# A change to a kernel

A Trainium2 kernel in Tile. Each change is traced through the code before it is run; then its result is given, and at the end why.

## The inputs

From the reference program:

~~~python
D_MODEL = 1024
BATCH = 1
SEQ = 128
DEPTH = 2
DEC_BATCH = 1
DEC_SEQ = 512
PAST_LEN = 128
GRID_W = 64
CHUNK = 128
Q_BLOCK = 128
A_WIDTH = D_MODEL // 2
A_GROUPS = 4
A_GC = A_WIDTH // A_GROUPS
HEAD_DIM = 64
N_Q = (D_MODEL // 2) // HEAD_DIM
N_KV = N_Q // 4
GQA = N_Q // N_KV
Q_W = N_Q * HEAD_DIM
KV_W = N_KV * HEAD_DIM
ROPE_THETA = 10000.0
C_HEAD = 64
C_WIDTH = D_MODEL // 2
C_HEADS = C_WIDTH // C_HEAD
DECAY_LORA = 64
AAA_LORA = 64
GATE_LORA = 128
N_DIR = 2
RWKV_FEAT = 3 * C_WIDTH + DECAY_LORA + AAA_LORA
GN_EPS = 64e-5
N_BRANCH = 3
D_FF = 4 * D_MODEL
ALPHA = (2 * DEPTH) ** 0.25
BETA = (8 * DEPTH) ** -0.25
IN_SIZES = (A_WIDTH, A_WIDTH, Q_W, KV_W, KV_W, 3 * C_WIDTH, N_DIR * (DECAY_LORA + AAA_LORA), GATE_LORA, N_BRANCH * D_MODEL)
IN_COLS = A_WIDTH * 2 + Q_W + 2 * KV_W + 3 * C_WIDTH + N_DIR * (DECAY_LORA + AAA_LORA) + GATE_LORA + N_BRANCH * D_MODEL
kernel_name = 'hybrid_diffusion_gmlp_gqa_rwkv7_step'
_first_inputs = setup_inputs
~~~

The reference program's inputs, by name, type and shape:

~~~text
x_prompt: float32 [1, 128, 1024]
x_sample: float32 [1, 512, 1024]
cache_k: float32 [1, 2, 128, 2, 64]
cache_v: float32 [1, 2, 128, 2, 64]
state_wkv: float32 [1, 2, 2, 8, 64, 64]
c: float32 [1, 1024]
c_ctx: float32 [1024]
w_ada: float32 [2, 1024, 6144]
b_ada: float32 [2, 6144]
w_in: float32 [2, 1024, 6784]
sgu_ln_g: float32 [2, 512]
sgu_ln_b: float32 [2, 512]
sgu_w: float32 [2, 4, 128, 128]
sgu_b: float32 [2, 4, 128]
q_norm: float32 [2, 64]
k_norm: float32 [2, 64]
rwkv_mu: float32 [2, 2, 1664]
rwkv_w0: float32 [2, 2, 512]
rwkv_w2: float32 [2, 2, 64, 512]
rwkv_a0: float32 [2, 2, 512]
rwkv_a2: float32 [2, 2, 64, 512]
rwkv_k_k: float32 [2, 512]
rwkv_k_a: float32 [2, 512]
rwkv_r_k: float32 [2, 8, 64]
rwkv_g2: float32 [2, 128, 512]
rwkv_lnx_g: float32 [2, 512]
rwkv_lnx_b: float32 [2, 512]
w_branch: float32 [2, 3, 512, 1024]
w_out: float32 [2, 1024, 1024]
ln1_g: float32 [2, 1024]
ln1_b: float32 [2, 1024]
w_up: float32 [2, 1024, 4096]
w_down: float32 [2, 4096, 1024]
ln2_g: float32 [2, 1024]
ln2_b: float32 [2, 1024]
~~~

## The kernel

This version passes the check below. Parts that the changes do not touch are left out, as marked.

~~~python
import math
from contextlib import ExitStack
from itertools import chain
import numpy as np
import concourse.bass as bass
import concourse.tile as tile
from concourse import mybir
from concourse._compat import with_exitstack
F32 = mybir.dt.float32
F32R = mybir.dt.float32r
AF = mybir.ActivationFunctionType
ALU = mybir.AluOpType
AX = mybir.AxisListType
D = 1024
DEPTH = 2
NP, NS = 128, 512
NTOK = NP + NS
NT = NTOK // 128
HALF = NTOK // 2
KT = D // 128
ALPHA = (2 * DEPTH) ** 0.25
KAPPA = 0.5 * math.exp(-0.5)
NCH = NTOK // 64
NI = 2 * NCH
CG = 11
MARKS = []
POOLT = (1, 3, 5, 7)
LASTP = (0, 1, 2)
FILL, NG, OUTER = 1, 24, True
TCARGS = dict(schedule_with_timeline_sim=True)
K13 = ["e0", "e1", "e2", "e3", "e4", "w", "w", "Ld", "ec", "bon", "bon", "Y0", "Y1"]
RAWB, WB = 3, 3
class Two(list):
    both = None
class Net:
    def __init__(self, ctx, tc, a, outs, depth):
        self.tc, self.nc, self.a, self.outs, self.depth = tc, tc.nc, a, outs, depth
        P = lambda **k: ctx.enter_context(tc.tile_pool(**k))
        self.const = P(name="const", bufs=1)
        self.lay = P(name="lay", bufs=2)
        self.hp_ = P(name="hp", bufs=4)
        self.w = P(name="w", bufs=2)
        self.big = P(name="big", bufs=2)
        self.kp = P(name="kp", bufs=1)
        self.sm = P(name="sm", bufs=2)
        self.dram = P(name="dram", bufs=1, space=bass.MemoryType.DRAM)
        self.psA = P(name="psA", bufs=1, space=bass.MemoryType.PSUM)
        self.psD = P(name="psD", bufs=1, space=bass.MemoryType.PSUM)
        self.psS = P(name="psS", bufs=1, space=bass.MemoryType.PSUM)
        self.psB = P(name="psB", bufs=2, space=bass.MemoryType.PSUM)
        self.five = self.D
        self.n = self.turn = 0
    def nm(self, s):
        self.n += 1
        return f"{s}{self.n}"
    def K(self, tag, dt=F32, n=640):
        return self.kp.tile([128, n], dt, tag=tag, name=self.nm(tag), bufs=2 if tag in ("w", "bon", "f", "P", "Q") else 1,
                            padded_shape=[128, 650])
    def even16(self):
        k = [self.K(t, F32R) for t in K13]
        r = self.rav([128, 3, NTOK], F32R)
        return k[:9] + [r[:, 0], r[:, 1], r[:, 2]] + k[9:]
    def odd16(self):
        slots = [self.L([128, 6, NTOK], F32R), self.L([128, 6, NTOK], F32R), self.rav([128, 3, NTOK], F32R)]
        return [s[:, i, :] for s in slots for i in range(s.shape[1])] + [self.big1("R1", [128, NTOK], F32R)]
    def rav(self, shape, dt=F32):
        return self.big.tile(shape, dt, tag="RAV", name=self.nm("RAV"))
    def A(self, s="pa", which=None):
        if which is None:
            self.turn = which = 1 - self.turn
        if which:
            t = self.A1(s)
            ps = Two([t[:, 0], t[:, 1]])
            ps.both = t[:, :, 0:HALF]
            return ps
        return Two([self.psA.tile([128, 512], F32, tag=f"A0{h}", name=self.nm(s)) for h in "ab"])
    def A1(self, s):
        return self.psA.tile([128, 2, 512], F32, tag="A1", name=self.nm(s))
    def D(self, s="pd"):
        return self.psD.tile([128, 512], F32, tag="D", name=self.nm(s))
    def Sp(self, s="ps"):
        return self.psS.tile([128, 512], F32, tag="S", name=self.nm(s))
    def B(self, s="pb"):
        return self.psB.tile([128, 512], F32, tag="B", name=self.nm(s))
    def S(self, shape, s="s", dt=F32, bufs=None):
        return self.sm.tile(shape, dt, tag=s, name=self.nm(s), **({"bufs": bufs} if bufs else {}))
    def L(self, shape, dt=F32):
        return self.big.tile(shape, dt, tag="L", name=self.nm("L"), padded_shape=None)
    def big1(self, tag, shape, dt=F32):
        return self.big.tile(shape, dt, tag=tag, name=self.nm(tag), bufs=1)
    def mark(self, label):
        MARKS.append((int(self.nc.cur_bb.bb.instructions[-1].name[2:]), label))
    def load(self, out, in_):
        self.nc.sync.dma_start(out=out, in_=in_)
    def wsplit(self, src, extra=False):
        return [self.whalf(src[:, 512 * i:512 * i + 512], extra) for i in range(2)]
    def whalf(self, src, extra=False):
        nc = self.nc
        raw = self.w.tile([128, 512], F32, tag="raw", name=self.nm("raw"), bufs=RAWB)
        self.load(raw, src)
        if extra:
            hi, lo = self.K("P", F32R)[:, 0:512], self.K("Q", F32R)[:, 0:512]
        else:
            hi = self.w.tile([128, 512], F32R, tag="hi", name=self.nm("hi"), bufs=WB)
            lo = self.w.tile([128, 512], F32R, tag="lo", name=self.nm("lo"), bufs=WB)
        self.split(raw, hi, lo)
        return hi, lo
    def mm_fm(self, ps, wb, xs, halves=(0, 1)):
        nc = self.nc
        n = len(xs)
        if len(halves) > 1 and ps.both is None and OUTER:
            for h in halves:
                self.mm_fm(ps, wb, xs, (h,))
            return
        for k, (xh, xl) in enumerate(xs):
            hi, lo = wb[k // 4]
            c = slice(128 * (k % 4), 128 * (k % 4) + 128)
            for p, (w, x) in enumerate(((hi, xh), (hi, xl), (lo, xh))):
                for h in halves:
                    nc.tensor.matmul(ps[h][:, 0:HALF], w[:, c], x[:, HALF * h:HALF * h + HALF],
                                     start=(k == 0 and p == 0), stop=(k == n - 1 and p == 2))
    def fm_blocks(self, srcs, xs, first2=False, pre=None):
        for i, src in enumerate(srcs):
            if first2 and i == 1:
                yield pend
                continue
            wb, ps = pre[0] if pre and i == 0 else self.wsplit(src), self.A("fm")
            if first2 and i == 0:
                wb2, pend = pre[1] if pre else self.wsplit(srcs[1], True), self.A("fm")
                for h in range(2):
                    self.mm_fm(ps, wb, xs, (h,))
# ... lines 132 to 134 left out
            yield ps
    def tm_out(self, by_token=False):
        if by_token:
            banks = self.A("tm") + [self.five("tm")] + self.A("tm")
            return [banks[i][:, 0:256] for i in (0, 1, 3, 4, 2)]
        a, b = self.A("tm"), self.five("tm")
        return [a[t % 2][:, 256 * (t // 2):256 * (t // 2) + 256] for t in range(4)] + [b[:, 0:256]]
    def wtm(self, src, extra=False):
        return [b for kh in range(2) for b in self.wsplit(src[kh].rearrange("p k c -> p (k c)"), extra and kh == 1)]
    def mm_tm(self, out, wbs, xs, by_token=False):
        nc = self.nc
        n = len(xs)
        order = [(k, t) for t in range(NT) for k in range(n)] if by_token else [(k, t) for k in range(n) for t in range(NT)]
        for k, t in order:
# ... lines 149 to 152 left out
            alone = by_token or t == 4
            for p, (x, w) in enumerate(((xh, hi), (xh, lo), (xl, hi))):
                nc.tensor.matmul(out[t], x[:, ts], w[:, c], start=(k == 0 and p == 0 and (alone or t < 2)),
                                 stop=(k == n - 1 and p == 2 and (alone or t > 1)))
    def ev(self, ps, t):
        if ps.both is not None:
            return [(t[:, 0:NTOK].rearrange("p (h n) -> p h n", h=2), ps.both)]
        return [(t[:, HALF * h:HALF * h + HALF], ps[h][:, 0:HALF]) for h in range(2)]
    def split(self, x, hi, lo):
        self.nc.scalar.activation(hi, x, AF.Copy)
        self.nc.vector.tensor_sub(lo, x, hi.bitcast(F32))
    def consts(self):
        nc, a = self.nc, self.a
        c = self.c = {}
        cT = self.const.tile([128, KT, 2], F32, name="cT")
        self.load(cT, a["cT"])
        sg = self.const.tile([128, KT, 2], F32, name="c_sg")
        nc.scalar.activation(sg, cT, AF.Tanh, scale=0.5)
        nc.vector.tensor_scalar(sg, sg, 0.5, 0.5, ALU.mult, ALU.add)
        nc.vector.tensor_mul(sg, sg, cT)
        c["silu"] = sg
        c["neghalf"] = self.const.tile([128, 16], F32, name="neghalf")
        nc.gpsimd.memset(c["neghalf"], -0.5)
    def consts2(self, names):
        nc, a, c = self.nc, self.a, self.c
        for name in names:
            narrow = name in ("maskf", "maskr", "E")
            t = self.K("P") if narrow else self.const.tile(list(a[name].shape), F32, name=f"c_{name}")
            if narrow:
                n = math.prod(a[name].shape[1:])
                t = t[0:a[name].shape[0], 0:n]
                self.load(t, a[name].rearrange("p a b -> p (a b)") if name == "E" else a[name])
                c[name] = self.const.tile(list(a[name].shape), mybir.dt.bfloat16, name=f"c_{name}")
                nc.gpsimd.tensor_copy(c[name].rearrange("p a b -> p (a b)") if name == "E" else c[name], t)
            else:
                self.load(t, a[name])
                c[name] = t
        if "E" in names:
            c["scanf"] = self.const.tile([128, NTOK], mybir.dt.bfloat16, name="scanf")
            nc.gpsimd.memset(c["scanf"], 1.0)
            nc.gpsimd.memset(c["scanf"][:, ::64], 0.0)
    def rstd(self, out, var, eps, n, scale=1.0):
        nc = self.nc
        nc.gpsimd.tensor_scalar(out, var, scale, eps, ALU.mult, ALU.add)
        nc.gpsimd.tensor_tensor(out=out, in0=out, in1=self.c["neghalf"][:, 0:n], op=ALU.pow)
    def ada_block(self, l, cb, on_pe=False, tags=("P",)):
        nc, a = self.nc, self.a
        j, half = cb // 2, cb % 2
        cs = self.c["silu"]
        rows = j in (2, 5)
        if on_pe:
            ps = self.D("ada")
        else:
            acc = self.big.tile([128, 2, 512], F32, tag="ab", name=self.nm("acc"))
        for k in range(KT):
            if k:
                yield
            self.mark(f"ada{l}")
            if tags is None:
                w = self.w.tile([128, 512], F32, tag="raw", name=self.nm("aw"), bufs=RAWB)
            else:
                w = self.K(tags[k % len(tags)])[:, 0:512]
            self.load(w, a["wada"][l, cb, k])
            if on_pe and rows:
                nc.tensor.matmul(ps[0:2, :], cs[:, k, :], w, start=(k == 0), stop=(k == KT - 1))
            elif on_pe:
                for t in range(4):
                    nc.tensor.matmul(ps[:, 128 * t + 2 * k:128 * t + 2 * k + 2], w[:, 128 * t:128 * t + 128], cs[:, k, :], start=True, stop=True)
            else:
                for s in range(2):
                    if k == 0:
                        nc.vector.tensor_scalar(acc[:, s], w, cs[:, k, s:s + 1], None, ALU.mult)
                    else:
                        nc.vector.scalar_tensor_tensor(acc[:, s], w, cs[:, k, s:s + 1], acc[:, s], ALU.mult, ALU.add)
        if rows:
            dst = self.grow[l][0 if j == 2 else 1][:, 512 * half:512 * half + 512]
            rt = "f" if tags is None else "Q"
            b, row = self.K("P" if rt == "Q" else "f"), self.K(rt)
            self.load(b[0:2, 0:512], a["bada_r"][l:l + 1, 512 * cb:512 * cb + 512].to_broadcast([2, 512]))
            if on_pe:
                nc.vector.tensor_add(row[0:2, 0:512], ps[0:2, :], b[0:2, 0:512])
                self.load(dst, row[0:2, 0:512])
                return
            for s in range(2):
                ps = self.D("ada")
                nc.tensor.matmul(ps[0:1, :], self.c["blk1"][:, 128:129], acc[:, s], start=True, stop=True)
                nc.vector.tensor_add(row[0:1, 0:512], ps[0:1, :], b[0:1, 0:512])
                self.load(dst[s:s + 1], row[0:1, 0:512])
                row = self.K(rt)
            return
        m = self.lc[l][f"mod{j}"]
        bb = self.lc[l]["bada"][:, 4 * cb:4 * cb + 4].unsqueeze(2).to_broadcast([128, 4, 2])
        if on_pe:
            red = self.S([128, 4, 2], "ared")
            nc.vector.tensor_reduce(red, ps.rearrange("p (t x) -> p t x", t=4)[:, :, 0:16].rearrange("p t (k s) -> p t s k", s=2), AX.X, ALU.add)
            src = red
        else:
            ps = self.D("ada")
            for t in range(4):
                for s in range(2):
                    nc.tensor.matmul(ps[:, 2 * t + s:2 * t + s + 1], acc[:, s, 128 * t:128 * t + 128],
                                     self.c["blk1"][:, 128:129], start=True, stop=True)
            src = ps[:, 0:8].rearrange("p (t s) -> p t s", s=2)
        nc.vector.tensor_tensor(out=m[:, 4 * half:4 * half + 4, :], in0=src, in1=bb, op=ALU.add)
    def layer_params(self, l):
        nc, a = self.nc, self.a
        c = {}
        self.lc[l] = c
        def new(shape, s):
            return self.lay.tile(shape, F32, tag=s, name=self.nm(s))
        for j in (0, 1, 3, 4):
            c[f"mod{j}"] = new([128, KT, 2], f"mod{j}")
        c["bada"] = new([128, 48], "bada")
        self.load(c["bada"], a["bada_f"][l])
        pp = new([128, a["pp"].shape[2]], "pp")
        self.load(pp, a["pp"][l])
        o = 0
        for name, n in PP:
            c[name] = pp[:, o:o + n]
            o += n
        c["omu"] = new([128, 26], "omu")
        nc.gpsimd.tensor_scalar(c["omu"], c["mu"], -1.0, 1.0, ALU.mult, ALU.add)
        for src, dst, m, b in (("w0", "w0h", 0.5, 0.0), ("a0", "a0h", 0.5, 0.0), ("k_k", "nkk", -1.0, 0.0),
                               ("k_k", "hkk", 0.5, 0.0), ("k_a", "hka", 0.5, 0.0), ("k_a", "oka", -0.5, 1.0)):
            c[dst] = new([128, c[src].shape[1]], dst)
            nc.gpsimd.tensor_scalar(c[dst], c[src], m, b, ALU.mult, ALU.add)
    def scale_bias(self, l, sh, sc, g=None, b=None):
        nc, c = self.nc, self.lc[l]
        scale, bias = self.S([128, KT, 2], "hsc", bufs=2), self.S([128, KT, 2], "hbi", bufs=2)
        nc.vector.tensor_scalar(scale, c[f"mod{sc}"], 1.0, None, ALU.add)
        if True:
            gb = lambda t: t.unsqueeze(2).to_broadcast([128, KT, 2])
            nc.vector.tensor_tensor(out=bias, in0=scale, in1=gb(b), op=ALU.mult)
            nc.vector.tensor_add(bias, bias, c[f"mod{sh}"])
            nc.vector.tensor_tensor(out=scale, in0=scale, in1=gb(g), op=ALU.mult)
        return scale, bias
    def h4(self):
        return self.hp_.tile([128, 4, NTOK], F32R, tag="h", name=self.nm("h"))
    def new_hT(self):
        g = [(self.h4(), self.h4()) for _ in range(2)]
        return g, [(g[k // 4][0][:, k % 4, :], g[k // 4][1][:, k % 4, :]) for k in range(KT)]
    def put_hT(self, hT, t, xt, sb, groups=(0, 1)):
        nc = self.nc
        scale, bias = sb
        s = 0 if t == 0 else 1
        ts = slice(128 * t, 128 * t + 128)
        for g in groups:
            hi, lo = hT[0][g]
            ps = self.B("tr")
            for q in range(4):
                k = 4 * g + q
                nc.tensor.transpose(ps[:, 128 * q:128 * q + 128], xt[:, 128 * k:128 * k + 128], self.c["ident"])
            f = self.K("f")[:, 0:512].rearrange("p (q n) -> p q n", q=4)
            for q in range(4):
                k = 4 * g + q
                pq, sc, bi = ps[:, 128 * q:128 * q + 128], scale[:, k, s:s + 1], bias[:, k, s:s + 1]
                if q < 2:
                    nc.scalar.activation(f[:, q], pq, AF.Identity, bias=bi, scale=sc)
                else:
                    nc.vector.tensor_scalar(f[:, q], pq, sc, bi, ALU.mult, ALU.add)
            nc.scalar.activation(hi[:, :, ts], f, AF.Copy)
            nc.vector.tensor_sub(lo[:, :, ts], f, hi[:, :, ts].bitcast(F32))
    def attn_proj(self, l, hT):
        self.mark(f"aprj{l}")
        nc, a, c = self.nc, self.a, self.c
        cs = [self.K("P"), self.K("P")]
        for i, n in enumerate(("cos", "sin")):
            self.load(cs[i][:, 0:320], a[n].rearrange("p t d -> p (t d)"))
        cos, sin = (x[:, 0:320].rearrange("p (t d) -> p t d", t=NT) for x in cs)
        def tables(name):
            g = self.S([128, 64], name, bufs=1)
# ... lines 324 to 335 left out
        for blk in range(3):
# ... lines 337 to 343 left out
            for t in range(NT):
# ... lines 345 to 350 left out
                rs = self.S([128, 4], "rs")
                nc.vector.tensor_reduce(rs[:, 0:n], q3, AX.X, ALU.add)
                self.rstd(rs[:, 0:n], rs[:, 0:n], 1e-6, n, 1.0 / 64)
                nc.vector.tensor_tensor(out=s3, in0=p3, in1=rs[:, 0:n].unsqueeze(2).to_broadcast([128, n, 64]), op=ALU.mult)
# ... lines 355 to 361 left out
                for h in range(2):
                    nc.vector.tensor_tensor(out=r5[:, :, :, h, :], in0=s5[:, :, :, 1 - h, :],
                                            in1=g5[:, :, h, :].unsqueeze(1).to_broadcast([128, n, 2, 16]), op=ALU.mult)
                if blk == 0 and t == 0:
                    self.load(self.outs["new_k"][0, l].rearrange("n h d -> n (h d)"), buf[:, 0:128])
                    self.load(self.outs["new_v"][0, l].rearrange("n h d -> n (h d)"), buf[:, 512:640])
# ... lines 368 to 373 left out
    def attn_core(self, l):
        nc, a, c = self.nc, self.a, self.c
        for g in range(2):
            self.mark(f"att{l}")
            kk = self.big1("F6", [128, 2, 768], F32R)
            kh, kl = kk[:, 0], kk[:, 1]
            V = self.big1("V", [128, 6, 64])
# ... lines 381 to 393 left out
            for t in range(NT):
                nc.tensor.transpose(ps[:, t // 4, 128 * (t % 4):128 * (t % 4) + 128], kt[:, 128 * t:128 * t + 128], c["ident"])
            for o, n, pv in ((0, 128, ps[:, 0, 0:128]), (256, 384, ps[:, 0, 128:512]), (640, 128, ps[:, 1, 0:128])):
                nc.scalar.activation(kh[:, o:o + n], pv, AF.Copy)
                nc.vector.tensor_sub(kl[:, o:o + n], pv, kh[:, o:o + n].bitcast(F32))
            for t in range(NT):
# ... lines 400 to 405 left out
                for h in range(4):
                    nc.tensor.transpose(ps[:, 0, 128 * h:128 * h + 128], qt[:, 128 * h:128 * h + 128], c["ident"])
                qs = self.big1("qs", [128, 4, 128], F32R)
                p3 = ps[:, 0].rearrange("p (h n) -> p h n", h=4)
                nc.scalar.activation(qs, p3, AF.Copy)
# ... lines 411 to 413 left out
                for h in range(4):
# ... lines 415 to 420 left out
                    for p, kw in enumerate((kh, kl)):
                        for c0, k0, w in ks:
                            nc.tensor.matmul(sc[:, c0:c0 + w], qs[:, h, :], kw[:, k0:k0 + w], start=(p == 0), stop=(p == 1))
                    mx = self.S([128, 1], "mx", bufs=4)
                    nc.vector.tensor_reduce(mx, view, AX.X, ALU.max)
                    nc.vector.tensor_scalar(mx, mx, -0.125, None, ALU.mult)
                    pt = self.K("P")
                    nc.scalar.activation(pt[:, 0:n], view, AF.Exp, bias=mx, scale=0.125, accum_out=sm[:, h:h + 1])
                    PT = self.K("Q")[:, 0:640].rearrange("p (k n) -> p k n", k=5)
                    n0 = min(nk, 3)
                    for k in range(nk):
                        dst = sc[:, 640 + 128 * k:768 + 128 * k] if k < 3 else o[:, 256 + 128 * (k - 3):384 + 128 * (k - 3)]
                        nc.tensor.transpose(dst, pt[:, 128 * k:128 * k + 128], c["ident"])
                    nc.scalar.activation(PT[:, 0:n0, :], sc[:, 640:640 + 128 * n0].rearrange("p (k n) -> p k n", k=n0), AF.Copy)
                    if nk == 5:
                        nc.scalar.activation(PT[:, 3:5, :], o[:, 256:512].rearrange("p (k n) -> p k n", k=2), AF.Copy)
                    for k in range(nk):
                        nc.tensor.matmul(o[:, 64 * h:64 * h + 64], PT[:, k, :], V[:, k + 1 if t else 0, :], start=(k == 0), stop=(k == nk - 1))
                nc.vector.reciprocal(sm, sm)
                ob = self.K("Q")
                nc.vector.tensor_tensor(out=ob[:, 0:256].rearrange("p (h d) -> p h d", h=4), in0=o[:, 0:256].rearrange("p (h d) -> p h d", h=4),
                                        in1=sm.unsqueeze(2).to_broadcast([128, 4, 64]), op=ALU.mult)
                for e in range(2):
                    nc.tensor.transpose(o[:, 256 + 128 * e:384 + 128 * e], ob[:, 128 * e:128 * e + 128], c["ident"])
                nc.scalar.activation(ob[:, 256:512], o[:, 256:512], AF.Copy)
                self.load(self.br[l][1][2 * g:2 * g + 2, :, 128 * t:128 * t + 128].rearrange("e p n -> p e n"),
                          ob[:, 256:512].rearrange("p (e n) -> p e n", e=2))
    def gmlp(self, l, hT):
        self.mark(f"gmlp{l}")
        nc, a, c = self.nc, self.a, self.c
        rows, ws = self.big1("F6", [128, 3, 512]), self.big1("qs", [128, 512])
        for i, n in enumerate(("sgu_ln_g", "sgu_ln_b")):
            self.load(rows[:, i], a[n][l:l + 1].to_broadcast([128, 512]))
        self.load(rows[:, 2], a["sgu_b"][l:l + 1].rearrange("o g n -> o (g n)").to_broadcast([128, 512]))
        self.load(ws.rearrange("p (g n) -> p g n", g=4), a["sguT"][l])
        for cb in range(2):
            wbs = self.wtm(a["win_t"][l, cb])
            out = self.tm_out()
            self.mm_tm(out, wbs, hT)
            for t in range(0, NT, 2):
                n = min(2, NT - t)
                v = self.K("f")[:, 0:256 * n].rearrange("p (t n) -> p t n", t=n)
                for i in range(n):
                    nc.scalar.activation(v[:, i], out[t + i], AF.Copy)
                self.load(self.vd[l][t:t + n, :, 256 * cb:256 * cb + 256].rearrange("t p n -> p t n"), v)
            yield
            self.mark(f"gmlp{l}")
        sT = [self.K("P"), self.K("P"), self.K("Q"), self.K("Q")]
        for t in range(NT):
# ... lines 470 to 472 left out
            nc.scalar.activation(v, v, AF.Identity, bias=nm, scale=rs)
            nc.gpsimd.tensor_tensor(out=v, in0=v, in1=rows[:, 0], op=ALU.mult)
            nc.gpsimd.tensor_tensor(out=v, in0=v, in1=rows[:, 1], op=ALU.add)
            ps = self.D("sg")
            for g in range(4):
                gs = slice(128 * g, 128 * g + 128)
                nc.tensor.matmul(ps[:, gs], v[:, gs], ws[:, gs], start=True, stop=True)
            for g in range(4):
                gs = slice(128 * g, 128 * g + 128)
                nc.vector.tensor_tensor(out=sT[g][:, 128 * t:128 * t + 128], in0=ps[:, gs], in1=rows[:, 2, gs], op=ALU.add)
        for i in range(4):
            wb = self.wsplit(a["win_f"][l, 15 + i].rearrange("p k c -> p (k c)"))
            ps = self.A("uA")
            self.mm_fm(ps, wb, hT)
# ... lines 487 to 491 left out
    def ln_stats(self, x, nch, eps):
        nc = self.nc
        st = self.S([128, 2, 6], "bn")
        n = x.shape[1] // nch
        for i in range(nch):
            nc.vector.bn_stats(st[:, i, :], x[:, n * i:n * i + n])
        mv = self.S([128, 2], "mv")
        nc.vector.bn_aggr(mv, st[:, 0:nch, :].rearrange("p a b -> p (a b)"))
        rs, nm = self.S([128, 1], "rsd"), self.S([128, 1], "nmr")
        self.rstd(rs, mv[:, 1:2], eps, 1)
        nc.vector.scalar_tensor_tensor(nm, mv[:, 0:1], -1.0, rs, ALU.mult, ALU.mult)
        return rs, nm
    def pad_evac(self, raw, ps):
        nc = self.nc
        nc.gpsimd.memset(raw[:, 0:1], 0.0)
        nc.gpsimd.memset(raw[:, 129:130], 0.0)
        nc.gpsimd.memset(raw[:, 642:643], 0.0)
        nc.scalar.activation(raw[:, 1:129], ps[0][:, 0:128], AF.Copy)
        nc.scalar.activation(raw[:, 130:322], ps[0][:, 128:320], AF.Copy)
        nc.scalar.activation(raw[:, 322:642], ps[1][:, 0:320], AF.Copy)
    def shift(self, d, raw, mu, omu, dst):
        nc = self.nc
        for s0, n0, n1 in ((1, 0, 128), (130, 128, 640)):
            n = n1 - n0
            o = dst(n0, n1)
            nb = s0 + (1 if d else -1)
            v = (lambda ap: ap.rearrange("p (c t) -> p c t", t=64)) if len(o.shape) == 3 else (lambda ap: ap)
            nc.scalar.activation(o, v(raw[:, s0:s0 + n]), AF.Copy, scale=omu)
            nc.vector.scalar_tensor_tensor(o, v(raw[:, nb:nb + n]), mu, o, ALU.mult, ALU.add)
    def rwkv_proj(self, l, hT, tiles, pre=None):
        self.mark(f"rproj{l}")
        nc, a, c, lc = self.nc, self.a, self.c, self.lc[l]
        outs = self.fm_blocks([a["win_f"][l, i].rearrange("p k c -> p (k c)") for i in tiles], hT, tiles[0] == 0, pre)
        for i, ps in zip(tiles, outs):
# ... lines 526 to 563 left out
    def head_pair(self, l, hp):
        nc, a, lc = self.nc, self.a, self.lc[l]
        s = {}
        s["lw"] = lw = self.S([128, 3, 128], "lw", bufs=1)
        for d in range(2):
            self.load(lw[:, d], a["wa2"][l, d, :, 128 * hp:128 * hp + 128])
        nc.gpsimd.tensor_scalar(lw[:, 2], self.c["blk1"][:, 0:128], lc["r_k"][:, hp:hp + 1], None, ALU.mult)
        s["bon"] = self.K("bon")
        s["Y"] = {}
        self.hs[hp] = s
        return s
# ... lines 575 to 608 left out
    def unit(self, l, hp, d):
        nc, a, c, lc = self.nc, self.a, self.c, self.lc[l]
        pair = self.head_pair(l, hp) if d == 0 else self.hs[hp]
        bon, lw = pair["bon"], pair["lw"]
# ... lines 613 to 618 left out
        RAV = self.rav([128, NCH, 3, 64])
        BK = self.big.tile([128, NCH, 2, 64], F32, tag="BK", name=self.nm("BK"), bufs=1)
# ... lines 621 to 624 left out
        raw = self.K("w", n=643)
        self.load(raw, self.rk[l][3 + 3 * hp + 0])
        self.shift(d, raw, col(mu, m(0)), col(omu, m(0)), lambda n0, n1: r[:, n0:n1])
        raw = self.K("w", n=643)
        self.load(raw, self.rk[l][3 + 3 * hp + 1])
        self.shift(d, raw, col(mu, m(1)), col(omu, m(1)), lambda n0, n1: k[:, n0:n1])
        raw = self.K("w", n=643)
# ... lines 632 to 650 left out
        ec = self.K("ec", n=650).rearrange("p (c t) -> p c t", t=65)
# ... lines 652 to 673 left out
            nc.tensor.matmul(ps[0:2, 0:HALF], c["blk1"][:, 129:131], k[:, HALF * h:HALF * h + HALF], start=True, stop=True)
            nc.scalar.activation(s4[:, 5 * h:5 * h + 5], ps[0:2, 0:HALF].rearrange("p (c f t) -> p c f t", f=2, t=32), AF.Copy)
        ssd = self.dram.tile([2, NCH, 2, 32], F32, name=self.nm("ssd"))
# ... lines 677 to 689 left out
        G = self.L([128, NI, 3, 64])
# ... lines 691 to 713 left out
        ad = self.dram.tile([2, NI, 32, 32], F32, name=self.nm("ad"))
# ... lines 715 to 717 left out
        NB = 2 * NI
        raw = self.big.tile([3 * NB, 1024], F32, tag="ab", name=self.nm("ab"))
# ... lines 720 to 729 left out
        T = self.S([3 * NB, CG, 32], "T", bufs=2)
# ... lines 731 to 746 left out
        td = self.dram.tile([2, NI, 32, 32], F32, name=self.nm("td"))
        tr = self.dram.tile([NI, 32, 32], F32, name=self.nm("tr"))
# ... lines 749 to 759 left out
        X = self.big1("X", [128, NI, 128])
# ... lines 761 to 788 left out
        R1 = self.big.tile([64, NI, 32], F32, tag="R1", name=self.nm("R1"), bufs=1)
        Z = R1
# ... lines 791 to 829 left out
        Y = pair["Y"][d] = self.K(f"Y{d}")
# ... lines 831 to 837 left out
        for q in range(8):
# ... lines 839 to 845 left out
            for s, cc in cs:
                for h in range(2):
                    kr, vr = slice(64 * h, 64 * h + 64), slice(64 - 64 * h, 128 - 64 * h)
                    nc.scalar.activation(St[kr, s, h, :], p4[kr, s, h, :], AF.Copy, scale=edge[kr, cc:cc + 1])
            for s, cc in cs:
                for h in range(2):
                    vr = slice(64 - 64 * h, 128 - 64 * h)
                    tr_ = slice(64 * (cc % 2), 64 * (cc % 2) + 64)
                    nc.scalar.activation(y4[tr_, cc // 2, h, :], p4[vr, s, h, :], AF.Copy)
            if q == 1:
                so = self.S([64, 2, 64], "so", bufs=1)
                for h in range(2):
                    kr = slice(64 * h, 64 * h + 64)
                    fs = self.Sp("fs")
                    nc.tensor.transpose(fs[0:64, 0:64], St[kr, 0, h, :], c["ident"][kr, kr])
                    nc.scalar.activation(so[:, h], fs[0:64, 0:64], AF.Copy)
                self.load(self.outs["new_s"][0, l, d, 2 * hp:2 * hp + 2].rearrange("h v k -> v h k"), so)
    def gates(self, l, hT):
        nc, a = self.nc, self.a
        for i in range(24):
            self.mark(f"gates{l}")
            wb = self.wsplit(a["win_f"][l, 19 + i].rearrange("p k c -> p (k c)"))
            ps = self.A("gl", 0 if i < NG else None)
            self.mm_fm(ps, wb, hT)
            t = self.K("f")
            for o, p in self.ev(ps, t):
                nc.scalar.activation(o, p, AF.Tanh, scale=0.5)
            self.load(self.gate[l][i], t)
            yield
    def branch_in(self, l, j):
        xs = []
        his, los = (self.L([128, 4, NTOK], F32R) if j == 2 else self.h4() for _ in range(2))
        for k in range(4):
            raw = self.K("P")
            self.load(raw, self.br[l][j][k])
            hi, lo = his[:, k, :], los[:, k, :]
            self.split(raw, hi, lo)
            xs.append((hi, lo))
        return xs
    def gated(self, l, j, dp, xs):
        nc, a = self.nc, self.a
        wb = self.wsplit(a["wbr"][l, j, dp].rearrange("p t k c -> p (t k c)"))
        gs = []
        for dt in range(2):
# ... lines 890 to 910 left out
    def merge_c(self, l):
# ... lines 912 to 914 left out
        slots = self.even16()
        mx = []
        for dp in range(4):
            gc = self.gated(l, 2, dp, xc)
            for dt in range(2):
                d = 2 * dp + dt
                acc = self.K("Q")
                self.load(acc, self.part[l][d])
                nc.vector.tensor_add(acc, acc, gc[dt])
                hi, lo = slots[2 * d:2 * d + 2]
                nc.scalar.activation(hi, acc, AF.Copy, scale=0.5)
                nc.vector.scalar_tensor_tensor(lo, acc, 0.5, hi.bitcast(F32), ALU.mult, ALU.subtract)
                mx.append((hi, lo))
        return mx
    class Res:
        pass
    def res_start(self, l, which, xsrc):
        r = self.Res()
        nc, a = self.nc, self.a
        r.l, r.which = l, which
        X, BK, F6 = self.big1("X", [128, 2, 1024]), self.big1("BK", [128, 1024]), self.big1("F6", [128, 1024])
        r.y = [X[:, 0], X[:, 1], BK, F6, self.big.tile([128, 1024], F32, tag="ab", name=self.nm("y"))]
        r.st = self.S([128, NT, 4, 6], "rst", bufs=1)
        return r
    def res_rows(self, r, xsrc):
# ... lines 940 to 944 left out
        else:
            half = [self.K(t)[:, 0:512] for t in K13[:8]]
        srcs = [self.grow[r.l][r.which][0:1], self.grow[r.l][r.which][1:2], a[ln + "_g"][r.l:r.l + 1], a[ln + "_b"][r.l:r.l + 1]]
        rows = []
        for i, src in enumerate(srcs):
            rows.append(half[2 * i:2 * i + 2])
            for h in range(2):
                self.load(half[2 * i + h], src[:, 512 * h:512 * h + 512].to_broadcast([128, 512]))
        r.g, r.lg, r.lb = rows[0:2], rows[2], rows[3]
        r.x = xsrc
    def res_x(self, r, t):
        for h in range(2):
            hs = slice(512 * h, 512 * h + 512)
            x = self.w.tile([128, 512], F32, tag="raw", name=self.nm("xr"), bufs=RAWB)
            self.load(x, r.x(t)[:, hs])
            yield x, r.y[t][:, hs], h
    def res_add(self, r, t, cb, ps):
        nc = self.nc
        cs = slice(256 * cb, 256 * cb + 256)
        y = r.y[t][:, cs]
        tmp = self.S([128, 256], "q1k", bufs=2)
        nc.vector.tensor_tensor(out=tmp, in0=ps, in1=r.g[0 if t == 0 else 1][cb // 2][:, 256 * (cb % 2):256 * (cb % 2) + 256], op=ALU.mult)
        nc.vector.tensor_add(y, y, tmp)
        nc.vector.bn_stats(r.st[:, t, cb, :], y)
    def res_norm(self, r, t, hT, sb, dst):
        nc = self.nc
        y = r.y[t]
# ... lines 972 to 974 left out
        self.rstd(rs, mv[:, 1:2], 1e-5, 1)
        if hT is None:
            nm2 = self.S([128, 1], "nm2")
            nc.vector.tensor_scalar(nm, mv[:, 0:1], -1.0, None, ALU.mult)
            nc.vector.scalar_tensor_tensor(nm2, mv[:, 0:1], -1.0, rs, ALU.mult, ALU.mult)
            for h in range(2):
                yh = y[:, 512 * h:512 * h + 512]
                if h and t in LASTP:
                    nc.scalar.activation(yh, yh, AF.Identity, bias=nm2, scale=rs)
                    nc.gpsimd.tensor_tensor(out=yh, in0=yh, in1=r.lg[h], op=ALU.mult)
                    nc.gpsimd.tensor_tensor(out=yh, in0=yh, in1=r.lb[h], op=ALU.add)
                    self.load(dst(t)[:, 512 * h:512 * h + 512], yh)
                    continue
                nc.vector.scalar_tensor_tensor(yh, yh, nm, r.lg[h], ALU.add, ALU.mult)
                nc.vector.scalar_tensor_tensor(yh, yh, rs, r.lb[h], ALU.mult, ALU.add)
                self.load(dst(t)[:, 512 * h:512 * h + 512], yh)
            return
        nc.vector.scalar_tensor_tensor(nm, mv[:, 0:1], -1.0, rs, ALU.mult, ALU.mult)
        nc.scalar.activation(y, y, AF.Identity, bias=nm, scale=rs)
        self.put_hT(hT, t, y, sb)
        for h in range(2):
            yh = y[:, 512 * h:512 * h + 512]
            nc.gpsimd.tensor_tensor(out=yh, in0=yh, in1=r.lg[h], op=ALU.mult)
            nc.gpsimd.tensor_tensor(out=yh, in0=yh, in1=r.lb[h], op=ALU.add)
        self.load(dst(t), y)
    def out_proj(self, l, mx, xsrc, xdst):
        self.mark(f"oproj{l}")
# ... lines 1002 to 1009 left out
        hT = self.new_hT()
        for cb in range(4):
            wbs = self.wtm(a["wout"][l, cb], cb == 3)
            out = self.tm_out(cb == 3)
            self.mm_tm(out, wbs, mx, cb == 3)
            for t in range(NT):
                self.res_add(r, t, cb, out[t])
                if cb == 3:
                    self.res_norm(r, t, hT, sb, xdst)
        return hT[1]
    def mlp(self, l, hT, xsrc, xdst, nxt, side):
        nc, a = self.nc, self.a
        r = self.res_start(l, 1, xsrc)
        NPC = 4
        for pc in range(NPC):
# ... lines 1025 to 1042 left out
            if pc == NPC - 1:
# ... lines 1044 to 1047 left out
                hN, sb = None, None
                if nxt is not None:
                    c = self.lc[l]
                    sb = self.scale_bias(nxt, 0, 1, c["ln2_g"], c["ln2_b"])
                    hN = self.new_hT()
                for t in range(NT):
                    for x, yh, h in self.res_x(r, t):
                        nc.gpsimd.tensor_tensor(out=yh, in0=yh, in1=r.g[0 if t == 0 else 1][h], op=ALU.mult)
                        nc.vector.scalar_tensor_tensor(yh, x, ALPHA, yh, ALU.mult, ALU.add)
            for cb in range(4):
                cs = slice(256 * cb, 256 * cb + 256)
                last = pc == NPC - 1 and cb == 3
                wbs = self.wtm(a["wdn"][l, pc, cb], last)
                out = self.tm_out(last)
                self.mm_tm(out, wbs, xs, last)
                for t in range(NT):
                    if pc == NPC - 1:
                        self.res_add(r, t, cb, out[t])
                        if last:
                            self.res_norm(r, t, hN, sb, xdst)
                    elif pc == 0:
                        nc.scalar.activation(r.y[t][:, cs], out[t], AF.Copy)
                    else:
                        nc.vector.tensor_tensor(out=r.y[t][:, cs], in0=out[t], in1=r.y[t][:, cs], op=ALU.add)
                for _ in range(3):
                    next(side, None)
                self.mark(f"mlp{l}")
        return hN and hN[1]
    def ada(self, blocks, tags=("P",)):
        for l, cb in blocks:
            yield from self.ada_block(l, cb, tags=tags)
            yield
    def mix(self, *gens):
        n = max(c for _, c in gens)
        for i in range(n + 1):
            for g, c in gens:
                for _ in range((i + 1) * c // n - i * c // n):
                    next(g, None)
        for g, _ in gens:
            for _ in g:
                pass
    def run(self):
        nc, a, tc = self.nc, self.a, self.tc
        self.lc = {}
        dt = lambda s, n: self.dram.tile(s, F32, name=n)
        dp = self.depth
        self.grow = [[dt([2, D], f"grow{l}_{w}") for w in range(2)] for l in range(dp)]
        self.br = [[[dt([128, NTOK], f"br{l}_{j}_{k}") for k in range(4)] if j != 1 else dt([4, 128, NTOK], f"br{l}_1") for j in range(3)] for l in range(dp)]
        self.rk = [[dt([128, 643], f"rk{l}_{i}") for i in range(15)] for l in range(dp)]
        self.gate = [[dt([128, NTOK], f"gate{l}_{i}") for i in range(24)] for l in range(dp)]
        self.part = [[dt([128, NTOK], f"part{l}_{i}") for i in range(8)] for l in range(dp)]
        self.vd = [dt([NT, 128, 512], f"vd{l}") for l in range(dp)]
        self.kvd = [dt([2, 128, NT, 128], f"kvd{l}") for l in range(dp)]
        self.qd = [dt([2, NT, 128, 256], f"qd{l}") for l in range(dp)]
        xmid = [[dt([128, D], f"xm{l}_{t}") for t in range(NT)] for l in range(dp)]
        xend = [[dt([128, D], f"xe{l}_{t}") for t in range(NT)] for l in range(dp - 1)]
        x0 = lambda t: a["x_prompt"][0] if t == 0 else a["x_sample"][0, 128 * (t - 1):128 * t, :]
        y0 = lambda t: self.outs["y_prompt"][0] if t == 0 else self.outs["y_sample"][0, 128 * (t - 1):128 * t, :]
        self.consts()
        self.layer_params(0)
        hT = self.new_hT()
        xs = [self.L([128, 3, 1024]), self.L([128, 3, 1024])]
        xs = [xs[t // 3][:, t % 3] for t in range(NT)]
        sc = self.S([128, KT, 2], "hsc", bufs=2)
        mods = self.lc[0]
        self.consts2(("ident", "blk1"))
        win = lambda i: a["win_f"][0, i].rearrange("p k c -> p (k c)")
        for g in range(2):
            self.mix((self.ada_block(0, g, True, K13[:7]), 8), (self.ada_block(0, 2 + g, False, K13[7:]), 8))
            gs = slice(4 * g, 4 * g + 4)
            nc.vector.tensor_scalar(sc[:, gs], mods["mod1"][:, gs], 1.0, None, ALU.add)
            if g == 0:
                for t in range(NT):
                    self.load(xs[t], x0(t))
                pre = [self.wsplit(win(0)), self.wsplit(win(1), True)]
            for t in range(NT):
                self.put_hT(hT, t, xs[t], (sc, mods["mod0"]), (g,))
        self.consts2(("maskf", "maskr", "E"))
        hT = hT[1]
        for l in range(dp):
            end = l == dp - 1
            self.five = self.D
            for _ in self.rwkv_proj(l, hT, range(6), None if l else pre):
                pass
            self.rwkv(l, [self.rwkv_proj(l, hT, range(6, 9)), self.gmlp(l, hT), self.rwkv_proj(l, hT, range(9, 15)), self.attn_proj(l, hT),
                          self.attn_core(l)], self.ada([(0, cb) for cb in range(4, 10)], tags=None) if l == 0 else iter(()))
            for _ in chain(self.gates(l, hT), self.merge_ab(l)):
                pass
            mx = self.merge_c(l)
            xs = x0 if l == 0 else (lambda t, l=l: xend[l - 1][t])
            xm = lambda t, l=l: xmid[l][t]
            self.five = self.B
            h2 = self.out_proj(l, mx, xs, xm)
            todo = [(0, 10), (0, 11)] if l == 0 else []
            if not end:
                self.layer_params(l + 1)
                todo += [(l + 1, cb) for cb in range(12)]
            hT = self.mlp(l, h2, xm, y0 if end else (lambda t, l=l: xend[l][t]), None if end else l + 1, self.ada(todo))
PP = [("mu", 26), ("w0", 8), ("a0", 8), ("k_k", 4), ("k_a", 4), ("r_k", 4), ("lnx_g", 4), ("lnx_b", 4),
      ("ln1_g", 8), ("ln1_b", 8), ("ln2_g", 8), ("ln2_b", 8)]
def pack(x):
    c = np.ascontiguousarray
    f = lambda n: np.asarray(x[n])
    o = {}
    for n in ("x_prompt", "x_sample", "cache_v", "sgu_ln_g", "sgu_ln_b", "sgu_b", "q_norm", "k_norm", "rwkv_g2",
              "ln1_g", "ln1_b", "ln2_g", "ln2_b"):
        o[n] = f(n)
    dp = f("w_in").shape[0]
    o["cT"] = c(np.stack([f("c_ctx"), f("c")[0]], 1).reshape(KT, 128, 2).transpose(1, 0, 2))
    o["wada"] = c(f("w_ada").reshape(dp, KT, 128, 12, 512).transpose(0, 3, 1, 2, 4))
    o["bada_r"] = f("b_ada")
    o["bada_f"] = c(f("b_ada").reshape(dp, 48, 128).transpose(0, 2, 1))
    w = f("w_in").reshape(dp, KT, 128, 53, 128)
    order = [26, 27, 28] + [14 + 4 * i + hp for hp in range(4) for i in range(3)] + [0, 1, 2, 3] + list(range(29, 53))
    o["win_f"] = c(w[:, :, :, order].transpose(0, 3, 2, 1, 4))
    w = f("w_in")[:, :, 512:1792].reshape(dp, 2, 4, 128, 5, 256)
    o["win_t"] = c(w.transpose(0, 4, 1, 3, 2, 5))
    o["wbr"] = c(f("w_branch").reshape(dp, 3, 4, 128, 4, 2, 128).transpose(0, 1, 4, 3, 5, 2, 6))
    o["wout"] = c(f("w_out").reshape(dp, 2, 4, 128, 4, 256).transpose(0, 4, 1, 3, 2, 5))
    o["wup"] = c(f("w_up").reshape(dp, KT, 128, 32, 128).transpose(0, 3, 2, 1, 4))
    o["wdn"] = c(f("w_down").reshape(dp, 4, 2, 4, 128, 4, 256).transpose(0, 1, 5, 2, 4, 3, 6))
    col = lambda n: f(n).reshape(dp, -1, 128)
# ... lines 1170 to 1180 left out
def shape_constants():
# ... lines 1182 to 1186 left out
    b[:64, 129] = b[64:, 130] = 1
    o["blk1"] = b
    s, t = np.arange(64)[:, None], np.arange(64)[None, :]
    for n, r, a in (("maskf", s <= t, s < t), ("maskr", s >= t, s > t)):
# ... lines 1191 to 1198 left out
    inv = f4(10000.0) ** (-np.arange(0, 32, 2, dtype=f4) / f4(32))
    cos, sin = np.ones((NTOK, 64), f4), np.zeros((NTOK, 64), f4)
    pos = np.arange(NS)
    for x, p in enumerate((pos // 64, pos % 64)):
        ang = p.astype(f4)[:, None] * inv[None, :]
        for h in range(2):
            cs = slice(32 * x + 16 * h, 32 * x + 16 * h + 16)
            cos[NP:, cs] = np.cos(ang)
            sin[NP:, cs] = np.sin(ang) * (1 if h else -1)
    for n, v in (("cos", cos), ("sin", sin)):
        o[n] = np.ascontiguousarray(v.reshape(NT, 128, 64).transpose(1, 0, 2))
    return o
@with_exitstack
def kernel_body(ctx: ExitStack, tc: tile.TileContext, a, outs, depth=DEPTH):
    Net(ctx, tc, a, outs, depth).run()
_OUTS = [("y_prompt", (1, NP, D)), ("y_sample", (1, NS, D)), ("new_k", (1, DEPTH, NP, 2, 64)),
         ("new_v", (1, DEPTH, NP, 2, 64)), ("new_s", (1, DEPTH, 2, 8, 64, 64))]
def kernel(**inputs):
    import concourse.bacc as _bacc
    from concourse.bass_utils import run_bass_kernel_spmd as _run
    nc = _bacc.Bacc("TRN2", target_bir_lowering=False, num_devices=1)
    arrays, a, outs = {}, {}, {}
    for name, v in {**pack(inputs), **shape_constants()}.items():
        v = np.ascontiguousarray(v)
        arrays[f"in_{name}_dram"] = v
        a[name] = nc.dram_tensor(f"in_{name}_dram", v.shape, mybir.dt.from_np(v.dtype), kind="ExternalInput").ap()
    for name, shape in _OUTS:
        outs[name] = nc.dram_tensor(f"out_{name}_dram", shape, F32, kind="ExternalOutput").ap()
# ... lines 1227 to 1231 left out
~~~

## The check

Each version is built for the chip and then run in the instruction-level simulator with its race detector on. The run must end, and the outputs must be finite and agree with the reference within bounds. A version can fail by a data race, a semaphore race, a deadlock, NaN or inf, wrong values, a read of memory that it has not written, or a refusal by the build. The simulator fills memory that was never written with NaN and refuses most reads of bytes that still belong to an earlier tile. Tile gives a tile its slot at its first write; tiles of one tag take their slots in the order in which the code first writes them, while other ready work may be reordered; a deadlock over slots is found when the kernel is built. The race detector takes semaphore waits and drains, with what follows from them, as order. Queue order serves between TensorE's matmuls and transposes, except in the row-tile case below; on another engine it does not order a compute instruction's write after an earlier compute instruction's read, whatever the distance. It also counts as data races, when nothing orders them, two engines on one PSUM bank and 32-partition quadrant, reads included; two matmuls from different row tiles of one tiling mode into one bank and quadrant; and two Pool instructions in which different Q7 cores both read or both write the same 16 partitions, the cores being counted from each operand's start partition. A wait on an engine's compute instruction covers its earlier compute instructions. Most reads of SBUF or PSUM bytes last written under another tensor's name are refused, padding included.

## Change 1, to the kernel above

~~~diff
--- before.py
+++ after.py
@@ -26,6 +26,7 @@
 MARKS = []
 POOLT = (1, 3, 5, 7)
 LASTP = (0, 1, 2)
+DVEK, PREX = 5, True
 FILL, NG, OUTER = 1, 24, True
 TCARGS = dict(schedule_with_timeline_sim=True)
 K13 = ["e0", "e1", "e2", "e3", "e4", "w", "w", "Ld", "ec", "bon", "bon", "Y0", "Y1"]
@@ -195,27 +196,28 @@
         nc = self.nc
         nc.gpsimd.tensor_scalar(out, var, scale, eps, ALU.mult, ALU.add)
         nc.gpsimd.tensor_tensor(out=out, in0=out, in1=self.c["neghalf"][:, 0:n], op=ALU.pow)
-    def ada_block(self, l, cb, on_pe=False, tags=("P",)):
+    def ada_block(self, l, cb, dve=KT, tags=("P",), wt=None):
         nc, a = self.nc, self.a
         j, half = cb // 2, cb % 2
         cs = self.c["silu"]
         rows = j in (2, 5)
-        if on_pe:
+        if dve < KT:
+            assert not rows
             ps = self.D("ada")
-        else:
+        if dve:
             acc = self.big.tile([128, 2, 512], F32, tag="ab", name=self.nm("acc"))
         for k in range(KT):
             if k:
                 yield
             self.mark(f"ada{l}")
-            if tags is None:
+            if wt is not None:
+                w = wt[k]
+            elif tags is None:
                 w = self.w.tile([128, 512], F32, tag="raw", name=self.nm("aw"), bufs=RAWB)
             else:
                 w = self.K(tags[k % len(tags)])[:, 0:512]
             self.load(w, a["wada"][l, cb, k])
-            if on_pe and rows:
-                nc.tensor.matmul(ps[0:2, :], cs[:, k, :], w, start=(k == 0), stop=(k == KT - 1))
-            elif on_pe:
+            if k >= dve:
                 for t in range(4):
                     nc.tensor.matmul(ps[:, 128 * t + 2 * k:128 * t + 2 * k + 2], w[:, 128 * t:128 * t + 128], cs[:, k, :], start=True, stop=True)
             else:
@@ -229,10 +231,6 @@
             rt = "f" if tags is None else "Q"
             b, row = self.K("P" if rt == "Q" else "f"), self.K(rt)
             self.load(b[0:2, 0:512], a["bada_r"][l:l + 1, 512 * cb:512 * cb + 512].to_broadcast([2, 512]))
-            if on_pe:
-                nc.vector.tensor_add(row[0:2, 0:512], ps[0:2, :], b[0:2, 0:512])
-                self.load(dst, row[0:2, 0:512])
-                return
             for s in range(2):
                 ps = self.D("ada")
                 nc.tensor.matmul(ps[0:1, :], self.c["blk1"][:, 128:129], acc[:, s], start=True, stop=True)
@@ -242,9 +240,15 @@
             return
         m = self.lc[l][f"mod{j}"]
         bb = self.lc[l]["bada"][:, 4 * cb:4 * cb + 4].unsqueeze(2).to_broadcast([128, 4, 2])
-        if on_pe:
+        if dve < KT:
             red = self.S([128, 4, 2], "ared")
-            nc.vector.tensor_reduce(red, ps.rearrange("p (t x) -> p t x", t=4)[:, :, 0:16].rearrange("p t (k s) -> p t s k", s=2), AX.X, ALU.add)
+            k0 = max(dve - 1, 0)
+            if dve:
+                for t in range(4):
+                    for s in range(2):
+                        o = 128 * t + 2 * k0 + s
+                        nc.tensor.matmul(ps[:, o:o + 1], acc[:, s, 128 * t:128 * t + 128], self.c["blk1"][:, 128:129], start=True, stop=True)
+            nc.vector.tensor_reduce(red, ps.rearrange("p (t x) -> p t x", t=4)[:, :, 2 * k0:16].rearrange("p t (k s) -> p t s k", s=2), AX.X, ALU.add)
             src = red
         else:
             ps = self.D("ada")
@@ -1113,13 +1117,20 @@
         self.consts2(("ident", "blk1"))
         win = lambda i: a["win_f"][0, i].rearrange("p k c -> p (k c)")
         for g in range(2):
-            self.mix((self.ada_block(0, g, True, K13[:7]), 8), (self.ada_block(0, 2 + g, False, K13[7:]), 8))
+            if g:
+                wt = [x[:, i, 0:512] for x in (self.rav([128, 3, NTOK]), self.rav([128, 3, NTOK])) for i in range(3)]
+                X, BK = self.big1("X", [128, 5, 512]), self.big1("BK", [128, 2, 512])
+                wt += [X[:, i] for i in range(5)] + [BK[:, i] for i in range(2)]
+            else:
+                wt = [self.K(t)[:, 0:512] for t in K13]
+            wt += [self.K(t)[:, 0:512] for t in ("P", "P", "Q")]
+            self.mix((self.ada_block(0, g, 0, wt=wt[::2]), 8), (self.ada_block(0, 2 + g, DVEK, wt=wt[1::2]), 8))
             gs = slice(4 * g, 4 * g + 4)
             nc.vector.tensor_scalar(sc[:, gs], mods["mod1"][:, gs], 1.0, None, ALU.add)
             if g == 0:
                 for t in range(NT):
                     self.load(xs[t], x0(t))
-                pre = [self.wsplit(win(0)), self.wsplit(win(1), True)]
+                pre = [self.wsplit(win(0)), self.wsplit(win(1), PREX)]
             for t in range(NT):
                 self.put_hT(hT, t, xs[t], (sc, mods["mod0"]), (g,))
         self.consts2(("maskf", "maskr", "E"))
~~~

### Trace

1. Hunks in order.
 - Constants: `DVEK, PREX = 5, True`, two module names.
 - `ada_block` signature and head: `on_pe` becomes a count `dve`. A PSUM tile of tag D is made if `dve < KT`, and an `ab` tile if `dve` is not zero. Weight tiles may come from `wt`.
 - k loop: `k >= dve` selects matmuls into `ps`, otherwise VectorE accumulates into `acc`. The row matmul is dropped.
 - Row blocks: the `on_pe` store is dropped.
 - Tail: eight extra matmuls put the `acc` sums at column `2 * k0`, and the reduce starts there.
 - `run`: lists of 16 weight slices per `g`, from K13, RAV, X and BK, plus `K(t)` for "P", "P", "Q". Both blocks of a `g` now pass through PE. `wsplit(win(1), PREX)` has the same value as before.

2. Are the list lengths and shapes right? For g = 0, K13 has 13 tags, and three more make 16; `wt[::2]` and `wt[1::2]` give 8 each. For g = 1, RAV gives 2 × 3 = 6, X gives 5, BK gives 2, which is 13, plus 3 makes 16. X at 5 × 512 = 2560 columns equals NI × 128 = 20 × 128 used under that tag later. BK at 1024 is below NCH × 128 = 1280, and RAV has its usual shape. No growth, so no space question.

3. Is the split sum right? With dve = 5, k = 0..4 go to `acc`, and k = 5, 6, 7 to columns 128t + 10..15. k0 = 4, so the acc reduction lands at 128t + 8 + s. The reduce reads columns 8..15, four values of k for each s. With dve = 0, k0 = 0 and columns 0..15 are read, all written. Each column is written by one matmul with `start=True`. That flag clears bits over the bank, but the Trainium skill's PSUM page says it clears bits and not data, and nothing accumulates here. The values are right and no unwritten column is read.

4. Row blocks: the calls in `run` use cb 0..3, so j is 0 or 1, and `assert not rows` holds. The later calls through `ada` leave `dve=KT`, so they take the old VectorE path. Nothing lost there.

5. Order of the mix. n = 8, each generator gets one `next` per round. Call the first block A (`dve` 0) and the second B (`dve` 5). The code order is A k0, B k0, A k1, B k1, and so on, with A k using wt[2k] and B k using wt[2k+1]. A's eighth `next` does k = 7 and its tail, and B's follows.

6. How many D slots do A and B need? `self.psD = P(name="psD", bufs=1, ...)` and one tag "D": one slot. A's `ps` is first written by its k = 0 matmul and is released after its `tensor_reduce`, which needs A's k = 7 matmuls. B's `ps` is first written at B k = 5, under the same tag, so B's k = 5, 6, 7 matmuls cannot begin until A has ended.
 Is that a deadlock by itself? B k = 5 stands before A k = 6 in the code, but the scheduler may put other ready work first. For g = 0 every wt tile has a slot of its own: w, bon and P have two each, Q one of two, the rest one. A's weights for k = 6 (Y0) and k = 7 (P) therefore load without B. A finishes, D is freed, B runs. For g = 0 the wait resolves.

7. Now g = 1, where the last three weights are again P, P, Q: wt[13] is P and is B k = 6; wt[14] is P and is A k = 7; wt[15] is Q and is B k = 7. Who holds P at that moment? Between the two passes `pre` runs `self.wsplit(win(1), PREX)` with True. `whalf` then takes `hi, lo = self.K("P", F32R)..., self.K("Q", F32R)...`, once for each of two halves. P has `bufs=2`, so those two `hi` tiles take both P slots after g = 0's weights are released, and the two `lo` tiles take both Q slots.

8. When are these tiles released? Their reader is the second block of `fm_blocks`, through `wb2, pend = pre[1]`. The matmul lines for `pend` are left out, but `mm_fm` shows the use: `hi, lo = wb[k // 4]`. Half 0 pairs with k = 0..3, half 1 with k = 4..7. hT slices k = 4..7 belong to group 1, written by `put_hT(..., (g,))` at g = 1.
 - Half 0's tiles need only group 0, so their matmuls could be moved ahead, and one P and one Q slot could come free.
 - Half 1's `hi` needs group 1, which needs the scale and bias from A and B of g = 1. Its P slot cannot come free before those end.

9. So can one P slot serve both wt[13] and wt[14]? Tiles of one tag are first written in code order: B k = 6 precedes A k = 7, so wt[13] takes the freed slot. It is released once B's k = 6 matmuls have read it. 6 ≥ DVEK = 5, so those matmuls write B's D tile, which by step 6 waits for A's reduce. A's reduce needs A k = 7, whose weights are wt[14], which need a P slot. The two P slots are held by wt[13] and by half 1 of win(1).
 The cycle: wt[14] waits for wt[13]'s release; that waits for the D bank; that waits for A's k = 7; that waits for wt[14]. The other slot waits for group 1, which waits for the same A. If half 0 is not moved ahead, both slots stay held and wt[13] itself cannot load. Either way no schedule gets through.

10. Was this there before? Earlier, g = 1 drew its weights from K13 only, with no P, and B took D only in its tail, after A. Both halves of the cycle come from this diff.

11. Remaining places. PSUM reads of D are by VectorE after PE, ordered by tile dependencies. The `acc` slices as stationary operands and `blk1` as moving are used as in the old tail, F32 from SBUF. No further finding.

12. Weighing: steps 2 to 4 close on values, shapes and legality. Steps 6 to 9 give a slot cycle over P and D in the second pass, independent of the order chosen. It should be met while the kernel is built, before any simulation, so a deadlock is expected.

Verdict before the run: it deadlocks (chance of passing: 4 in 100).

### Result

The version deadlocked.

~~~text
DeadlockException: Deadlock detected!
Tile q1k722_4809 (needed by I-4810, InstMemset from kernel.py::838) is waiting for a slot of tag 'q1k' of pool 'sm' (bufs=2); all of that tag's slots are held by q1k355_2395, q1k502_3360.
Tile ec242_1727 (needed by I-1728, InstMemset from kernel.py::658) is waiting for a slot of tag 'ec' of pool 'kp' (bufs=1); all of that tag's slots are held by ec146_1077.
Tile tr80_580 (needed by I-581, InstMatmult from kernel.py::308) is waiting for a slot of tag 'B' of pool 'psB' (bufs=2); all of that tag's slots are held by tr76_556, tr78_568.
Tile P69_466 (needed by I-531, InstDMACopy from kernel.py::95) is waiting for a slot of tag 'P' of pool 'kp' (bufs=2); all of that tag's slots are held by P52_397, P68_465.
Tile ada72_474 (needed by I-517, InstMatmult from kernel.py::222) is waiting for a slot of tag 'D' of pool 'psD' (bufs=1); all of that tag's slots are held by ada71_468.
Tile X395_2715 (needed by I-2716, InstMemset from kernel.py::767) is waiting for a slot of tag 'X' of pool 'big' (bufs=1); all of that tag's slots are held by X218_1621.
Tile lw413_2843 (needed by I-2846, InstTensorScalarPtr from kernel.py::574) is waiting for a slot of tag 'lw' of pool 'sm' (bufs=1); all of that tag's slots are held by lw130_1032.
Tile fm102_770 (needed by I-771, InstMatmult from kernel.py::121) is waiting for a slot of tag 'A1' of pool 'psA' (bufs=1); all of that tag's slots are held by fm89_631.
Tile hi100_766 (needed by I-768, InstActivation from kernel.py::163) is waiting for a slot of tag 'hi' of pool 'w' (bufs=3); all of that tag's slots are held by hi43_379, hi46_385, hi97_760.
Tile raw113_893 (needed by I-894, InstDMACopy from kernel.py::95) is waiting for a slot of tag 'raw' of pool 'w' (bufs=3); all of that tag's slots are held by raw104_823, raw107_829, raw99_764.
Tile q5897_5844 (needed by I-5845, InstDMACopy from kernel.py::95) is waiting for a slot of tag 'q5' of pool 'sm' (bufs=1); all of that tag's slots are held by q5559_3795.
[cut]
~~~

## Trying a fix

Step 9 found it: in the second pass P68_465 is wt[13], P69_466 is wt[14], P52_397 is half 1's hi of win(1); ada71_468 is A's D tile, ada72_474 is B's. The last three weights need slots outside P and Q.

~~~diff
--- before.py
+++ after.py
@@ -1124,5 +1124,5 @@
             else:
                 wt = [self.K(t)[:, 0:512] for t in K13]
-            wt += [self.K(t)[:, 0:512] for t in ("P", "P", "Q")]
+            wt += [self.K(t)[:, 0:512] for t in (K13[:3] if g else ("P", "P", "Q"))]
             self.mix((self.ada_block(0, g, 0, wt=wt[::2]), 8), (self.ada_block(0, 2 + g, DVEK, wt=wt[1::2]), 8))
             gs = slice(4 * g, 4 * g + 4)
~~~

In the second pass e0, e1 and e2 are held only by first-pass weights, and that pass finishes alone. A's k = 7 weights then load without B, A's reduce frees D, and B follows. Each list still has 16 slices and no tag grows. The wait over D remains but resolves as in the first pass. A fault hidden behind the deadlock, in the new PSUM sums or the reused RAV, X and BK slots, is the remaining risk. Chance of passing: 90 in 100.

The patched version passed the check.

The pass confirms that moving wt[13] to wt[15] off P and Q removes the slot cycle. The build orders the second pass, though the patched version was not run on a chip. It is a cure, and keeps the change whole; its price is that three loads wait for first-pass readers of e0, e1 and e2. "The last three weights need slots outside P and Q" is too strong: moving wt[14] alone to another free tag would break the cycle.

## Why change 1 failed

The rule comes from the code's `bufs` and from the check's statement that tiles of one tag are first written in code order: an earlier-written tile of a blocked generator may keep the slot that the running one needs.

On a chip. The build stops while the instructions are being ordered, so no program exists and nothing reaches a chip.

The trace in hindsight. The forecast was right, by the real cause, and the patched version's pass bears it out. Step 9 decided it. One detail is false: step 6 says "weights for k = 6 (Y0)", but with `wt[::2]` the first block's k = 6 is wt[12], which is Y1; Y0 is wt[11], the second block's k = 5. The conclusion for g = 0 is unaffected, as every tag there has enough slots. Step 8 rested on left-out `pend` lines, and step 9 left open whether half 0 would be moved ahead. The failing run settles it: of the prefetched `hi` tiles only half 1's still holds a P slot, so half 0's had been released and wt[13] did get its slot.

To carry over. When interleaved generators share an output tag with too few slots for all of them and also draw input tiles from one pool tag, count the input tag's slots against every tile still held by earlier code, a prefetch for example. Then follow code order: a tile of the blocked generator that comes first can hold the slot the running one needs.
